# A change to a kernel

A Trainium2 kernel in raw Bass for eight cores. Each change is traced through the code before it is run; then its result is given, and at the end why.

## The inputs

From the reference program:

~~~python
D_MODEL = 1024
BATCH = 8
SEQ = 4096
DEPTH = 2
N_MIXERS = 2
D_FF = 2816
CONV_WIDTH = 31
ATTN_GROUPS = ((128, 1), (512, 4), (2048, 16))
N_GROUPS = len(ATTN_GROUPS)
HEADS_PER_GROUP = 8
HEAD_DIM = 128
QKV_COLS = N_GROUPS * 3 * HEADS_PER_GROUP * HEAD_DIM
ATTN_OUT = HEADS_PER_GROUP * HEAD_DIM
ATTN_BLOCK = 128
NORM_EPS = 1e-6
N_CONV_LAYERS = (DEPTH + N_MIXERS - 1) // N_MIXERS
N_ATTN_LAYERS = DEPTH // N_MIXERS
kernel_name = "hybrid_conformer_conv_dilated_attn_macaron"
def setup_inputs(seed: int = 0) -> dict:
    key = jax.random.key(seed)
    ks = jax.random.split(key, 16)
    nrm = lambda k, shape, scale: jax.random.normal(k, shape, jnp.float32) * scale
    return {
        "x": nrm(ks[0], (BATCH, SEQ, D_MODEL), 1.0),
        "norm_g": 1.0 + nrm(ks[1], (DEPTH, 3, D_MODEL), 0.02),
        "ffn_w_in": nrm(ks[2], (DEPTH, 2, D_MODEL, 2 * D_FF), D_MODEL ** -0.5),
        "ffn_w_out": nrm(ks[3], (DEPTH, 2, D_FF, D_MODEL), D_FF ** -0.5),
        "conv_w_pw1": nrm(ks[4], (N_CONV_LAYERS, D_MODEL, 2 * D_MODEL), D_MODEL ** -0.5),
        "conv_b_pw1": nrm(ks[5], (N_CONV_LAYERS, 2 * D_MODEL), 0.01),
        "conv_w_dw": nrm(ks[6], (N_CONV_LAYERS, CONV_WIDTH, D_MODEL), CONV_WIDTH ** -0.5),
        "conv_b_dw": nrm(ks[7], (N_CONV_LAYERS, D_MODEL), 0.01),
        "conv_norm_g": 1.0 + nrm(ks[8], (N_CONV_LAYERS, D_MODEL), 0.02),
        "conv_w_pw2": nrm(ks[9], (N_CONV_LAYERS, D_MODEL, D_MODEL), D_MODEL ** -0.5),
        "conv_b_pw2": nrm(ks[10], (N_CONV_LAYERS, D_MODEL), 0.01),
        "attn_w_qkv": nrm(ks[11], (N_ATTN_LAYERS, D_MODEL, QKV_COLS), D_MODEL ** -0.5),
        "attn_q_norm": 1.0 + nrm(ks[12], (N_ATTN_LAYERS, N_GROUPS, HEAD_DIM), 0.02),
        "attn_k_norm": 1.0 + nrm(ks[13], (N_ATTN_LAYERS, N_GROUPS, HEAD_DIM), 0.02),
        "attn_w_o": nrm(ks[14], (N_ATTN_LAYERS, ATTN_OUT, D_MODEL), ATTN_OUT ** -0.5),
    }
~~~

## The kernel

This version passes the check below. Parts that the changes do not touch are left out, as marked.

~~~python
import collections
import contextlib
import numpy as np
import concourse.bass as bass
import concourse.mybir as mybir
from concourse.bass_utils import run_bass_kernel_spmd
F32 = mybir.dt.float32
BF16 = mybir.dt.bfloat16
AF = mybir.ActivationFunctionType
ALU = mybir.AluOpType
P = 128
D = 1024
DC = 8
FF = 2816
FC = 22
T = 512
NHEAD = 8
DIL = (1, 4, 16)
# ... lines 19 to 29 left out
STQ = "act"
class Res:
    __slots__ = ("w", "r")
    def __init__(self):
        self.w = None
        self.r = {}
def mkres(n):
    return [Res() for _ in range(n)]
# ... lines 38 to 41 left out
class Prog:
    ENG = ("pe", "act", "dve", "pool", "sp")
    def __init__(self, nc):
        self.nc = nc
        self.sem = {e: nc.alloc_semaphore(name="cs_" + e) for e in self.ENG if e != "sp"}
# ... lines 47 to 51 left out
    def chan(self, name):
        c = Chan(self.nc, f"{name}_{len(self.chans)}")
        self.chans.append(c)
        return c
    def op(self, eng, fn, reads=(), writes=(), inc=True, chan=None, chain=False):
# ... lines 57 to 76 left out
        for k, (s, v) in evs.items():
            if eng != "sp" and s is self.sem[eng]:
# ... lines 79 to 83 left out
            waits.append((s, v))
# ... lines 85 to 96 left out
        self.q[eng].append((waits, fn, incs))
# ... lines 98 to 106 left out
    def barrier(self):
        evs = []
        for e in self.ENG:
            if e != "sp" and self.cnt[e] > 0:
                evs.append((self.sem[e], self.cnt[e]))
        for c in self.chans:
            if c.n > 0:
                evs.append((c.sem, c.n * 16))
        for e in self.ENG:
            waits = []
            for s, v in evs:
                if e != "sp" and s is self.sem[e]:
# ... lines 119 to 122 left out
                waits.append((s, v))
            self.q[e].append((waits, None, None))
# ... lines 125 to 147 left out
        self.res = Res()
class WStream:
    def __init__(self, K, kind, slots, plan):
        self.K = K
        self.kind = kind
# ... lines 153 to 174 left out
    def parts(self, idx):
# ... lines 176 to 179 left out
    def issue(self):
        K = self.K
        pg = K.pg
# ... lines 183 to 201 left out
        parts = self.parts(idx)
        k0, k1 = parts[self.part]
        last = self.part == len(parts) - 1
        w = 256 if self.kind == "A" else 128
        st = K.load_part(self.kind, idx, k0, k1)
# ... lines 207 to 224 left out
class Kern:
    def __init__(self, S=4096):
        self.S = S
        self.NT = S // T
        self.nc = bass.Bass("TRN2", target_bir_lowering=False, dynamic_dma_scratch_size=1024)
        self.pg = Prog(self.nc)
# ... lines 231 to 237 left out
        self.loads = collections.deque()
# ... lines 239 to 248 left out
    def srcA(self, idx):
# ... lines 250 to 257 left out
        if idx < 120:
            g, hh = divmod(idx - 96, 8)
            return self.d_qkv, g * 3072 + hh * 128, g * 3072 + 1024 + hh * 128
        g, pr = divmod(idx - 120, 4)
        c0 = g * 3072 + 2048 + pr * 256
# ... lines 263 to 276 left out
    def load_part(self, kind, idx, k0, k1):
        pg = self.pg
# ... lines 279 to 282 left out
        st, stres, ch = self.stageF[s], self.stage_res[s], self.stage_ch[s]
        if kind == "A":
            src, ca, cb = self.srcA(idx)
# ... lines 286 to 294 left out
        else:
            src, kc, c0 = self.srcB(idx)
# ... lines 297 to 300 left out
    def cast_part(self, out, s, n, sres):
        pg = self.pg
        st, stres = self.stageF[s], self.stage_res[s]
# ... lines 304 to 326 left out
        while k not in ws.done:
# ... lines 328 to 336 left out
    def preconv(self):
# ... lines 338 to 344 left out
        for kind, idx in items:
# ... lines 346 to 351 left out
            for k0 in range(0, kc, pn):
# ... lines 353 to 365 left out
                st, stres = self.stageF[s], self.stage_res[s]
                op("pool", lambda e, ob=ob, st=st, n=n: e.tensor_copy(out=ob, in_=st[:, 0:n]), reads=[stres], writes=[ores])
                yield
                op(STQ, lambda e, ob=ob, scr=scr, k0=k0, k1=k1, w=w: e.dma_start(out=scr[:, k0 * w:k1 * w], in_=ob),
# ... lines 370 to 373 left out
            conv.add(idx)
    def pump(self, n=1):
        while n > 0 and self.bg:
# ... lines 377 to 379 left out
            except StopIteration:
                self.bg.popleft()
    def pump2(self):
        if self.bg2:
            try:
                next(self.bg2[0])
            except StopIteration:
                self.bg2.popleft()
# ... lines 388 to 391 left out
    def drain(self, tag=None):
        while self.bg and (tag is None or any(t == tag for t, _ in self.bg)):
            self.pump(1)
    def bank(self):
        b = self.banks[self.bank_i % self.ring]
        self.bank_i += 1
        return b
    def sbank(self):
        self.sb_i += 1
        return self.banks[6 + self.sb_i % 2]
    def dram_in(self, name, shape, dt=F32):
        return self.nc.dram_tensor(name, list(shape), dt, kind="ExternalInput").ap()
    def build(self):
        nc, pg, S, NT = self.nc, self.pg, self.S, self.NT
        op = pg.op
        self.d_x = self.dram_in("x", [S, D])
# ... lines 408 to 414 stand in the diff
        self.d_win = [win[i] for i in range(4)]
        self.d_wout = [wout[i] for i in range(4)]
        self.d_pw1 = self.dram_in("conv_w_pw1", [D, 2 * D])
        self.d_pw2 = self.dram_in("conv_w_pw2", [D, D])
        self.d_qkv = self.dram_in("attn_w_qkv", [D, 9216])
        self.d_wo = self.dram_in("attn_w_o", [D, D])
        self.d_out = nc.dram_tensor("out", [S, D], F32, kind="ExternalOutput").ap()
        wA = nc.dram_tensor("wA", [NA, P, 2048], BF16).ap()
        wB = nc.dram_tensor("wB", [NB, P, FF], BF16).ap()
        self.wA = [wA[i] for i in range(NA)]
        self.wB = [wB[i] for i in range(NB)]
        self.wA_res = mkres(NA)
        self.wB_res = mkres(NB)
        self.xs = nc.dram_tensor("xs", [NT, P, DC * T], F32).ap()
        self.xs_res = mkres(NT)
        self.qk_s = nc.dram_tensor("qk_s", [3, 2, NHEAD, P, S], BF16).ap()
        self.v_s = nc.dram_tensor("v_s", [3, S, D], BF16).ap()
        self.ao_s = nc.dram_tensor("ao_s", [NHEAD, P, S], BF16).ap()
        dg_s = nc.dram_tensor("dg_s", [16, P, 2304], BF16).ap()
        self.dg_s = [dg_s[c] for c in range(16)]
        self.dgs_res = mkres(16)
        up_d = nc.dram_tensor("up_d", [2, DC, P, 512], BF16).ap()
        hs_d = nc.dram_tensor("hs_d", [2, DC, P, 512], BF16).ap()
        self.up_d = [[up_d[s][c] for c in range(DC)] for s in range(2)]
        self.hs_d = [[hs_d[s][c] for c in range(DC)] for s in range(2)]
        self.up_res = [mkres(DC) for _ in range(2)]
        self.hs_res = [mkres(DC) for _ in range(2)]
        self.att_res = Res()
        self.ao_res = Res()
        with contextlib.ExitStack() as top:
            sb = lambda name, shape, dt: top.enter_context(nc.sbuf_tensor(name, list(shape), dt))
            self.ps = top.enter_context(nc.psum_tensor("bank", [P, 4096], F32))
# ... lines 447 to 450 left out
            self.ident_f = sb("ident_f", [P, P], F32)
            self.ones_b = sb("ones_b", [P, P], BF16)
# ... lines 453 to 496 left out
            with contextlib.ExitStack() as es:
                self.sbp = lambda name, shape, dt: es.enter_context(nc.sbuf_tensor("p1_" + name, list(shape), dt))
# ... lines 499 to 535 left out
            with contextlib.ExitStack() as es:
                self.sbp = lambda name, shape, dt: es.enter_context(nc.sbuf_tensor("p2_" + name, list(shape), dt))
# ... lines 538 to 543 left out
            with contextlib.ExitStack() as es:
                self.sbp = lambda name, shape, dt: es.enter_context(nc.sbuf_tensor("p3_" + name, list(shape), dt))
# ... lines 546 to 578 left out
    def alloc_common(self, ns, ng, nh):
        sbp, pg = self.sbp, self.pg
        self.slotsA = [sbp(f"slotA{i}", [P, 2048], BF16) for i in range(6)]
        self.slotsB = [sbp(f"slotB{i}", [P, FF], BF16) for i in range(3)]
        self.xT = [sbp(f"xT{i}", [P, DC, T], F32) for i in range(ns)]
# ... lines 584 to 608 left out
    def alloc_phase1(self):
        sbp, pg = self.sbp, self.pg
# ... lines 611 to 613 left out
        NU = 32 * UW
# ... lines 615 to 625 left out
        q0 = 2 * NU
# ... lines 627 to 675 left out
    def fetch_x(self, s, i):
        src = self.d_x[i * T:(i + 1) * T, :].rearrange("(p b) d -> p b d", b=4)
# ... lines 678 to 686 left out
        for dc in range(DC):
# ... lines 688 to 705 left out
    def store_out(self, s, i):
        op = self.pg.op
        for tb in range(4):
# ... lines 709 to 723 left out
            dst = self.d_out[i * T:(i + 1) * T, :].rearrange("(p b) d -> b p d", b=4)[tb]
# ... lines 725 to 732 left out
    def stat_chunk(self, a, src, src_res, dc):
# ... lines 734 to 741 left out
        dst, dres = (self.accb[a], self.accb_res[a]) if dc == DC - 1 else (acc, self.acc_res[a])
        op("pool", lambda e: e.tensor_tensor(out=dst[:, :], in0=acc[:, :], in1=sq[:, :], op=ALU.add),
           reads=[self.acc_res[a], self.sq_res[k]], writes=[dres])
    def stat_close(self, a, lead=1, poly=False):
        op = self.pg.op
        for _ in range(lead):
# ... lines 748 to 761 left out
        dst, dres = self.rstd[k], self.rstd_res[k]
# ... lines 763 to 768 left out
        for dc in range(DC):
# ... lines 770 to 779 left out
        for dc in range(DC):
# ... lines 781 to 800 left out
    def ffn_out(self, gs, s, slot, sres, dc):
        op = self.pg.op
        xT, xres = self.xT[s], self.xT_res[s]
# ... lines 804 to 811 left out
    def ffn_pair(self, li, gnext, first=False):
# ... lines 813 to 824 left out
        st = [None, None]
        for s, dc in self.order(DC, 1, 2):
# ... lines 827 to 846 left out
        for dc in range(DC):
# ... lines 848 to 851 left out
    def pw1(self, s, c, slot, sres):
# ... lines 853 to 862 left out
        ui = self.ust_i % 4
# ... lines 864 to 870 left out
    def up_read(self, s, c):
# ... lines 872 to 874 left out
        src = self.up_d[s][c].rearrange("(q k) (p m) -> (k p) q m", q=4, p=4)
# ... lines 876 to 908 left out
    def conv_pair(self):
# ... lines 910 to 912 left out
        for _ in range(4):
            self.load_dg()
        st = []
# ... lines 916 to 990 left out
    def h_write(self, s, c, up):
        dst = self.hs_d[s][c].rearrange("(q k) (p m) -> (k p) q m", q=4, p=4)
# ... lines 993 to 997 left out
    def conv_out(self, s, held):
        op = self.pg.op
        h, h_res = self.h[s], self.h_res[s]
        xT, xres = self.xT[s], self.xT_res[s]
        a = self.new_stat()
        for dc in range(DC):
            if dc % 2 == 0 and s == 0:
                held.append(self.wsA.acquire())
            slot, sres = held[dc // 2]
            sv = slot[:, :].rearrange("p (a c) -> p a c", c=256)
            b = self.bank()
            self.mm8(b, sv, dc % 2, h, h_res, sres)
            op("dve", lambda e, b=b, dc=dc: e.scalar_tensor_tensor(out=xT[:, dc, :], in0=b.t[:, :], scalar=self.vcol[:, dc, 10:11],
                                                                   in1=xT[:, dc, :], op0=ALU.add, op1=ALU.add),
               reads=[b.res, xres[dc], self.c_res], writes=[xres[dc]])
            self.stat_chunk(a, xT[:, dc, :], [xres[dc]], dc)
# ... lines 1014 to 1016 left out
        self.bg.append((("norm", s), self.norm_h(a, s, s, 2, 2 if s == 0 else 1)))
    def qk_unit(self, s, i, g, hh, slot, sres):
# ... lines 1019 to 1022 left out
        bi = self.bank_i % self.ring
        bq, bk = self.bank(), self.bank()
        both = self.ps[:, bi * 512:(bi + 2) * 512]
        self.mm8(bq, sv, 0, h, h_res, sres)
        if self.pend is not None:
# ... lines 1028 to 1035 left out
        def tail():
            o0, o1 = self.banks[6], self.banks[7]
            for w, o in ((0, o0), (1, o1)):
                op("pe", lambda e, w=w, o=o: e.matmul(o.t[:, :], self.ones_b[:, :], sqh[:, w * T:(w + 1) * T], start=True, stop=True),
                   reads=[sqr, self.c_res], writes=[o.res], inc=(w == 1))
            op("act", lambda e: e.activation(out=r2, in_=self.ps[:, 3072:4096], func=AF.Ln, bias=self.epsc[:, 1:2]),
               reads=[o0.res, o1.res, self.c_res], writes=[r2r])
            op("act", lambda e: e.activation(out=r2, in_=r2, func=AF.Exp, scale=-0.5), reads=[r2r], writes=[r2r])
            qi = self.qst_i % 3
            self.qst_i += 1
            for w, b in ((0, bq), (1, bk)):
# ... lines 1047 to 1056 stand in the diff
                op("dve", lambda e, ov=ov, iv=iv, rv=rv, col=col: e.scalar_tensor_tensor(
                    out=ov, in0=iv, scalar=self.qkcol[:, col:col + 1], in1=rv, op0=ALU.mult, op1=ALU.mult),
                   reads=[b.res, r2r, self.c_res], writes=[self.qst_res[qi]])
            dst = self.qk_s[g, :, hh, :, i * T:(i + 1) * T].rearrange("w e t -> e w t")
            self.put_store(lambda: op(
                "sp", lambda e: e.dma_start(out=dst, in_=self.qst[qi].rearrange("e (w t) -> e w t", w=2)),
                reads=[self.qst_res[qi]], chan=self.qst_ch[qi]))
        self.pend = tail
    def put_store(self, f):
        while self.qstores:
            self.qstores.pop(0)()
        self.qstores.append(f)
    def qk_flush(self):
        if self.pend is not None:
            self.pend()
            self.pend = None
    def v_unit(self, h, h_res, i, g, pr, slot, sres):
# ... lines 1074 to 1082 left out
        for t2 in range(2):
            b = self.bank()
            for q in range(2):
                tb = t2 * 2 + q
                for dc in range(DC):
                    op("pe", lambda e, b=b, dc=dc, tb=tb, q=q: e.matmul(
                        b.t[:, q * 256:(q + 1) * 256], rows(dc, tb), sv[:, dc, :],
                        start=(dc == 0), stop=(dc == DC - 1)),
                       reads=[sres, h_res[dc]], writes=[b.res], inc=(dc == DC - 1 and q == 1))
            outv = self.vst[k][:, t2 * 2:t2 * 2 + 2, :]
            inv = b.t[:, :].rearrange("p (q c) -> p q c", c=256)
            op("dve", lambda e, outv=outv, inv=inv: e.tensor_copy(out=outv, in_=inv), reads=[b.res], writes=[self.vst_res[k]])
            self.qk_flush()
        c0 = pr * 256
        def store():
            if g == 2:
                for p in range(4):
                    dst = self.v_s[2].rearrange("(b p i a) c -> p i a b c", b=4, p=4, i=self.NT)[p][i][:, :, c0:c0 + 256]
                    op("sp", lambda e, p=p, dst=dst: e.dma_start(out=dst, in_=self.vst[k][32 * p:32 * p + 32, :, :]),
                       reads=[self.vst_res[k]], chan=self.vst_ch[k], chain=(p > 0))
                return
# ... lines 1104 to 1110 stand in the diff
        self.active = "A"
        held = {}
        units = [(0, g, hh) for g in range(3) for hh in range(NHEAD)] + [(1, g, pr) for g in range(3) for pr in range(4)]
        nxt = i + 2 < self.NT
        n = len(units)
        seq = [(s, k) for s, k in self.order(n, 3) if not (s == 1 and k >= n - NDEF)]
        ha, hb, hc = self.hsel
        owed = 0
        for s, k in seq:
            if k == 0:
                self.drain(("norm", s))
# ... lines 1122 to 1124 left out
            kind, g, u = units[k]
            if k == 12 and nxt:
                self.fetch_x(s, i + 2 + s)
            if kind == 0:
# ... lines 1129 to 1131 left out
            if s == 1:
                self.wsA.release()
                if k == n - NDEF - 1:
                    for _ in range(owed):
                        self.wsA.release()
                    owed = -1
            elif k >= n - NDEF:
# ... lines 1139 to 1142 left out
            if kind == 1 and u == 0 and g == 0 and nxt:
                self.bg.append((("load", s), self.load_x(s, i + 2 + s)))
                if s == 1:
                    self.bg.append((("norm", 0), self.norm_x(0, hc)))
            self.tick(1 if kind == 1 else 0)
        if nxt:
            self.drain()
            self.bg.append((("norm", 1), self.norm_x(1, ha)))
# ... lines 1151 to 1154 left out
        for kind, g, u in units[n - NDEF:]:
            self.defer.append(lambda g=g, u=u: late(g, u))
# ... lines 1157 to 1159 left out
        if not nxt:
            while self.defer:
                self.defer.popleft()()
                self.tick()
        while self.qstores:
            self.qstores.pop(0)()
    def load_a(self, i):
        op = self.pg.op
        s, k = i % 3, i % 2
        op("sp", lambda e: e.dma_start(out=self.xT[s][:, :, :].rearrange("p a t -> p (a t)"), in_=self.xs[i]),
           reads=[self.xs_res[i]], writes=self.xT_res[s], chan=self.ch_xin[s])
        op("sp", lambda e: e.dma_start(out=self.aot[k][:, :, :],
                                       in_=self.ao_s[:, :, i * T:(i + 1) * T].rearrange("h e t -> e h t")),
           reads=[self.ao_res], writes=[self.aot_res[k]], chan=self.ch_ao[k])
# ... lines 1174 to 1176 left out
    def wo(self, i):
        op = self.pg.op
        s, k = i % 3, i % 2
        self.drain(("load", i))
        self.active = "B"
        xT, xres = self.xT[s], self.xT_res[s]
        a = self.new_stat()
        for dc in range(DC):
            slot, sres = self.wsB.acquire()
            sv = slot[:, 0:DC * 128].rearrange("p (a c) -> p a c", c=128)
            b = self.bank()
            for hh in range(NHEAD):
# ... lines 1189 to 1369 stand in the diff
    j = np.arange(P)[:, None]
# ... lines 1371 to 1377 stand in the diff
    for p in range(4):
        rows = slice(p, P, 4)
        tab = np.zeros((32, 32, LAG, 4), np.float32)
        for l in range(LAG):
            for s in range(4):
                lag = 4 * l + s - p
                if 0 <= lag < CW:
                    tab[:, :, l, s] = w_dw[CW - 1 - lag].reshape(32, 32).T
        cst[rows, 0:1152] = tab.reshape(32, 1152)
        cst[rows, 1152:1184] = b_dw.reshape(32, 32).T
        cst[rows, 1184:1216] = norm_g.reshape(32, 32).T
        cst[rows, 1216:1248] = np.eye(32, dtype=np.float32)
        cst[rows, 1248 + p:1376:4] = 1.0
    return cst
def make_in_maps(inputs, n_cores=8, S=4096):
    f = lambda a: np.ascontiguousarray(np.asarray(a, dtype=np.float32))
    ident, mask = host_consts()
    vrow = np.concatenate([
# ... lines 1396 to 1400 left out
    ], axis=0)
    qkn = np.concatenate([f(inputs["attn_q_norm"]).reshape(3, 128), f(inputs["attn_k_norm"]).reshape(3, 128)], axis=0)
    shared = {
        "convtab": conv_table(f(inputs["conv_w_dw"]).reshape(CW, D), f(inputs["conv_b_dw"]).reshape(D), f(inputs["conv_norm_g"]).reshape(D)),
        "vrow": f(vrow), "qkn": f(qkn), "ident": ident, "maskneg": mask,
# ... lines 1406 to 1414 left out
    for c in range(n_cores):
        m = dict(shared)
        m["x"] = np.ascontiguousarray(x[c, :S])
        maps.append(m)
# ... lines 1419 to 1424 left out
    res = run_bass_kernel_spmd(k.nc, maps, core_ids=list(range(8)))
    out = np.stack([np.asarray(r["out"], dtype=np.float32) for r in res.results], axis=0)
    return out
~~~

## The check

Each version is built for the chip and then run in the instruction-level simulator with its race detector on. The run must end, and the outputs must be finite and agree with the reference within bounds. A version can fail by a data race, a semaphore race, a deadlock, NaN or inf, wrong values, a read of memory that it has not written, or a refusal by the build. The simulator fills memory that was never written with NaN and refuses most reads of bytes that still belong to an earlier tile.

## Change 1, to the kernel above

~~~diff
--- before.py
+++ after.py
@@ -408,7 +408,7 @@
         d_vrow = self.dram_in("vrow", [NVR, D])
         d_qkn = self.dram_in("qkn", [6, 128])
         d_ident = self.dram_in("ident", [P, P])
-        self.d_mask = self.dram_in("maskneg", [P, 256])
+        self.d_mask = self.dram_in("maskneg", [P, 1024])
         self.d_ctab = self.dram_in("convtab", [P, 1376])
         win = self.dram_in("ffn_w_in", [4, D, 2 * FF])
         wout = self.dram_in("ffn_w_out", [4, FF, D])
@@ -1047,10 +1047,10 @@
                 col = w * 3 + g
                 ov, iv, rv = self.qst[qi][:, w * T:(w + 1) * T], b.t[:, :], r2[:, w * T:(w + 1) * T]
                 if g == 2:
-                    ov = ov.rearrange("x (b n) -> x n b", b=4)
-                    iv = iv.rearrange("x (n b) -> x n b", b=4)
-                    rv = rv.rearrange("x (n b) -> x n b", b=4)
-                elif g == 0:
+                    ov = ov.rearrange("x (b n) -> x b n", b=4)
+                    iv = iv.rearrange("x (n b) -> x b n", b=4)
+                    rv = rv.rearrange("x (n b) -> x b n", b=4)
+                elif g == 0 and w == 1:
                     ov = ov.rearrange("x (m p) -> x p m", p=4)
                     iv = iv.rearrange("x (p m) -> x p m", p=4)
                     rv = rv.rearrange("x (p m) -> x p m", p=4)
@@ -1104,7 +1104,7 @@
             if g == 0:
                 dst = self.v_s[0, i * T:(i + 1) * T, c0:c0 + 256].rearrange("(m p) c -> m p c", p=4)
             else:
-                dst = self.v_s[1].rearrange("(p i m) c -> i m p c", p=4, i=self.NT)[i][:, :, c0:c0 + 256]
+                dst = self.v_s[1, i * T:(i + 1) * T, c0:c0 + 256].rearrange("(p m) c -> m p c", p=4)
             op("sp", lambda e: e.dma_start(out=dst, in_=self.vst[k]), reads=[self.vst_res[k]], chan=self.vst_ch[k])
         self.put_store(store)
     def qkv_pair(self, i):
@@ -1189,181 +1189,253 @@
                 op("pe", lambda e, b=b, sv=sv, hh=hh: e.matmul(b.t[:, :], sv[:, hh, :], self.aot[k][:, hh, :],
                                                                start=(hh == 0), stop=(hh == NHEAD - 1)),
                    reads=[sres, self.aot_res[k]], writes=[b.res], inc=(hh == NHEAD - 1))
-            op("dve", lambda e, b=b, dc=dc: e.tensor_tensor(out=xT[:, dc, :], in0=b.t[:, :], in1=xT[:, dc, :], op=ALU.add),
+            xv = xT[:, dc, :].rearrange("x (p a b) -> x p a b", p=4, a=32)
+            bv = b.t[:, :].rearrange("x (b p a) -> x p a b", b=4, p=4)
+            op("dve", lambda e, xv=xv, bv=bv: e.tensor_tensor(out=xv, in0=bv, in1=xv, op=ALU.add),
                reads=[b.res, xres[dc]], writes=[xres[dc]])
             self.stat_chunk(a, xT[:, dc, :], [xres[dc]], dc)
             self.wsB.release()
             self.tick()
         self.bg.appendleft((("norm", s), self.norm_h(a, s, k, 5, 2)))
     def attention(self):
-        nc, pg, S = self.nc, self.pg, self.S
+        pg, S, NT = self.pg, self.S, self.NT
         op = pg.op
         sbp = self.sbp
+        NB4 = 4
+        NBLK = S // 128
+        CC = S // 4
+        SC = float(np.sqrt(128.0))
         self.ident_b = sbp("ident_b", [P, P], BF16)
-        self.mask_b = sbp("mask_b", [P, 256], BF16)
-        maskf = sbp("maskf", [P, 256], F32)
+        mask_b = sbp("mask_b", [P, 2, 512], BF16)
+        maskf = sbp("maskf", [P, 1024], F32)
         r_m = Res()
+        kraw = sbp("kraw", [P, S], BF16)
+        kraw_res = mkres(4)
+        ch_kr = [pg.chan(f"kraw{c}") for c in range(4)]
+        qs = [sbp(f"qs{i}", [P, S], BF16) for i in range(NB4)]
+        ks = [sbp(f"ks{i}", [P, S], BF16) for i in range(NB4)]
+        vs = [sbp(f"vs{i}", [P, NBLK, P], BF16) for i in range(NB4)]
+        q_res = [mkres(4) for _ in range(NB4)]
+        k_res = [mkres(4) for _ in range(NB4)]
+        v_res = [mkres(4) for _ in range(NB4)]
+        ch_q = [[pg.chan(f"qs{i}_{c}") for c in range(4)] for i in range(NB4)]
+        ch_k = [[pg.chan(f"ks{i}_{c}") for c in range(4)] for i in range(NB4)]
+        ch_v = [[pg.chan(f"vs{i}_{c}") for c in range(4)] for i in range(NB4)]
+        Pt = [sbp(f"Pt{g}", [P, 12, 256], BF16) for g in range(3)]
+        Pt_res = [mkres(12) for _ in range(3)]
+        oacc = sbp("oacc", [P, S], F32)
+        lacc = sbp("lacc", [P, S], F32)
+        oacc_res, lacc_res = mkres(NT), mkres(NT)
+        ot = [sbp(f"ot{i}", [P, T], F32) for i in range(3)]
+        lt = [sbp(f"lt{i}", [P, T], F32) for i in range(3)]
+        aost = [sbp(f"aost{i}", [P, T], BF16) for i in range(3)]
+        ot_res, lt_res, aost_res = mkres(3), mkres(3), mkres(3)
+        ch_ao = [pg.chan(f"aost{i}") for i in range(3)]
+        GO = (2, 0, 1)
+        def load(j, c):
+            if j >= 3 * NHEAD:
+                return
+            hh, g = j // 3, GO[j % 3]
+            bi = j % NB4
+            cs = slice(c * CC, (c + 1) * CC)
+            if g == 2:
+                op("sp", lambda e: e.dma_start(out=kraw[:, cs], in_=self.qk_s[g, 1, hh][:, cs]),
+                   reads=[self.att_res], writes=[kraw_res[c]], chan=ch_kr[c])
+                op("pool", lambda e: e.tensor_copy(
+                    out=ks[bi][:, :].rearrange("p (r i a) -> p r i a", r=16, i=NT)[:, :, 2 * c:2 * c + 2, :],
+                    in_=kraw[:, cs].rearrange("p (i r a) -> p r i a", r=16, i=2)),
+                   reads=[kraw_res[c]], writes=[k_res[bi][c]])
+            else:
+                op("sp", lambda e: e.dma_start(out=ks[bi][:, cs], in_=self.qk_s[g, 1, hh][:, cs]),
+                   reads=[self.att_res], writes=[k_res[bi][c]], chan=ch_k[bi][c])
+            op("sp", lambda e: e.dma_start(out=qs[bi][:, cs], in_=self.qk_s[g, 0, hh][:, cs]),
+               reads=[self.att_res], writes=[q_res[bi][c]], chan=ch_q[bi][c])
+            src = self.v_s[g, cs, hh * 128:(hh + 1) * 128].rearrange("(kb p) e -> p kb e", p=P)
+            op("sp", lambda e: e.dma_start(out=vs[bi][:, c * 8:c * 8 + 8, :], in_=src),
+               reads=[self.att_res], writes=[v_res[bi][c]], chan=ch_v[bi][c])
+        for j in range(NB4):
+            for c in range(4):
+                load(j, c)
         op("sp", lambda e: e.dma_start(out=maskf[:, :], in_=self.d_mask), writes=[r_m], chan=pg.chan("mask"))
-        op("pool", lambda e: e.tensor_copy(out=self.ident_b[:, :], in_=self.ident_f[:, :]), reads=[self.c_res], writes=[self.c_res])
-        op("pool", lambda e: e.tensor_copy(out=self.mask_b[:, :], in_=maskf[:, :]), reads=[r_m], writes=[self.c_res])
-        NBLK = S // 128
-        kraw = sbp("kraw", [P, S], BF16)
-        kraw_res = Res()
-        ch_kr = pg.chan("kraw")
-        NBUF = 3
-        qs = [sbp(f"qs{i}", [P, S], BF16) for i in range(NBUF)]
-        ks = [sbp(f"ks{i}", [P, S], BF16) for i in range(NBUF)]
-        vs = [sbp(f"vs{i}", [P, NBLK, P], BF16) for i in range(NBUF)]
-        qs_res, ks_res, vs_res = mkres(NBUF), mkres(NBUF), mkres(NBUF)
-        ch_q = [pg.chan(f"qs{i}") for i in range(NBUF)]
-        ch_k = [pg.chan(f"ks{i}") for i in range(NBUF)]
-        ch_v = [pg.chan(f"vs{i}") for i in range(NBUF)]
-        Pt = sbp("Pt", [P, NBLK, 256], BF16)
-        Pt_res = mkres(NBLK)
-        oaccs = [sbp(f"oacc{i}", [P, S], F32) for i in range(2)]
-        laccs = [sbp(f"lacc{i}", [P, S], F32) for i in range(2)]
-        oacc_ress, lacc_ress = mkres(2), mkres(2)
-        pend_ao = None
-        aost = sbp("aost", [P, S], BF16)
-        aost_res = Res()
-        ch_ao = pg.chan("aost")
-        SC = float(np.sqrt(128.0))
-        iters = [(hh, g) for hh in range(NHEAD) for g in range(3)]
-        def loads(it):
-            hh, g = iters[it]
-            d = DIL[g]
-            nb = (S // d) // 128
-            bi = it % NBUF
-            op("sp", lambda e, bi=bi, g=g, hh=hh: e.dma_start(out=qs[bi][:, :], in_=self.qk_s[g, 0, hh]),
-               reads=[self.att_res], writes=[qs_res[bi]], chan=ch_q[bi])
-            if g < 2:
-                op("sp", lambda e, bi=bi, g=g, hh=hh: e.dma_start(out=ks[bi][:, :], in_=self.qk_s[g, 1, hh]),
-                   reads=[self.att_res], writes=[ks_res[bi]], chan=ch_k[bi])
+        op("dve", lambda e: e.tensor_copy(out=self.ident_b[:, :], in_=self.ident_f[:, :]), reads=[self.c_res], writes=[self.c_res])
+        op("dve", lambda e: e.tensor_copy(out=mask_b[:, :, :].rearrange("x k c -> x (k c)"), in_=maskf[:, :]),
+           reads=[r_m], writes=[self.c_res])
+        def close(b, kind, parts, cols, dst, res):
+            for n, (lhs, rhs, out, rd) in enumerate(parts):
+                op("pe", lambda e, lhs=lhs, rhs=rhs, out=out, n=n: e.matmul(out, lhs, rhs, start=(n == 0), stop=False),
+                   reads=rd, writes=[b.res], inc=False)
+            if cols is None:
+                mv = mask_b[:, kind, 0:512].rearrange("x (k two c) -> x k two c", k=2, two=2)[:, :, 0, :]
+                bv = b.t[:, 0:256].rearrange("x (k c) -> x k c", k=2)
             else:
-                op("sp", lambda e, g=g, hh=hh: e.dma_start(out=kraw[:, :], in_=self.qk_s[g, 1, hh]),
-                   reads=[self.att_res], writes=[kraw_res], chan=ch_kr)
-                op("pool", lambda e, bi=bi: e.tensor_copy(out=ks[bi][:, :].rearrange("p (r i a) -> p r i a", r=16, i=self.NT),
-                                                          in_=kraw[:, :].rearrange("p (i r a) -> p r i a", r=16, i=self.NT)),
-                   reads=[kraw_res], writes=[ks_res[bi]])
-            for r in range(d):
-                src = self.v_s[g, r * nb * 128:(r + 1) * nb * 128, hh * 128:(hh + 1) * 128].rearrange("(kb p) e -> p kb e", p=P)
-                op("sp", lambda e, bi=bi, src=src, r=r, nb=nb: e.dma_start(out=vs[bi][:, r * nb:(r + 1) * nb, :], in_=src),
-                   reads=[self.att_res], writes=[vs_res[bi]], chan=ch_v[bi], chain=(r > 0))
-        def block(t, g, r, n, nq):
-            if g == 0:
-                return t[:, n * 128:(n + nq) * 128]
-            if g == 1:
-                return t[:, n * T:(n + nq) * T].rearrange("x (j c) -> x j c", j=nq)[:, :, r * 128:r * 128 + 128]
-            return t[:, n * 4 * T:(n + nq) * 4 * T].rearrange("x (j c) -> x j c", j=4 * nq)[:, :, r * 32:r * 32 + 32]
-        def accum(t, g, r, n0, nn):
-            if g == 0:
-                i = n0 // 4
-                return t[:, i * T:(i + 1) * T].rearrange("x (p m) -> x p m", p=4)
-            if g == 1:
-                return t[:, n0 * T:(n0 + nn) * T].rearrange("x (n c) -> x n c", n=nn)[:, :, r * 128:r * 128 + 128]
-            b, p = divmod(r, 4)
-            return t[:, :].rearrange("x (n p a b) -> x n p a b", p=4, a=32, b=4)[:, :, p, :, b]
-        def bview(bt, g, nn):
-            if g == 0:
-                return bt[:, :].rearrange("x (m p) -> x p m", p=4)
-            if g == 1:
-                return bt[:, 0:nn * 128].rearrange("x (n c) -> x n c", n=nn)
-            return bt[:, 0:nn * 128].rearrange("x (n a) -> x n a", a=32)
-        loads(0)
-        loads(1)
-        it = 0
-        for hh in range(NHEAD):
-            oacc, lacc = oaccs[hh % 2], laccs[hh % 2]
-            oacc_res, lacc_res = oacc_ress[hh % 2], lacc_ress[hh % 2]
-            for g in range(3):
-                d = DIL[g]
-                L = S // d
-                nb = L // 128
-                bi = it % NBUF
-                if it + 2 < len(iters):
-                    loads(it + 2)
-                it += 1
-                def scores(r, n0):
-                    for kb in range(n0, min(n0 + 4, nb)):
-                        nq = 2 if kb < nb - 1 else 1
-                        blk = r * nb + kb
-                        b = self.bank()
-                        kap = ks[bi][:, blk * 128:(blk + 1) * 128] if g == 2 else block(ks[bi], g, r, kb, 1)
-                        qap = block(qs[bi], g, r, kb, nq)
-                        op("pe", lambda e, b=b, kap=kap, qap=qap, nq=nq: e.matmul(b.t[:, 0:128 * nq], kap, qap, start=True, stop=False),
-                           reads=[ks_res[bi], qs_res[bi]], writes=[b.res], inc=False)
-                        op("pe", lambda e, b=b, nq=nq: e.matmul(b.t[:, 0:128 * nq], self.ident_b[:, :], self.mask_b[:, 0:128 * nq],
-                                                                start=False, stop=True),
-                           reads=[self.c_res], writes=[b.res])
-                        op("act", lambda e, b=b, blk=blk, nq=nq: e.activation(out=Pt[:, blk, 0:128 * nq], in_=b.t[:, 0:128 * nq],
-                                                                             func=AF.Exp, scale=SC),
-                           reads=[b.res], writes=[Pt_res[blk]])
-                def pv(r, n0):
-                    nn = min(4, nb - n0)
-                    bo, bl = self.bank(), self.bank()
-                    blk0 = r * nb + n0
-                    for n in range(n0, n0 + nn):
-                        blk = r * nb + n
-                        o = bo.t[:, (n - n0) * 128:(n - n0 + 1) * 128]
-                        last = (n == n0 + nn - 1)
-                        if n > 0:
-                            op("pe", lambda e, o=o, bi=bi, blk=blk: e.matmul(o, vs[bi][:, blk - 1, :], Pt[:, blk - 1, 128:256],
-                                                                             start=True, stop=False),
-                               reads=[vs_res[bi], Pt_res[blk - 1]], writes=[bo.res], inc=False)
-                        op("pe", lambda e, o=o, bi=bi, blk=blk, n=n: e.matmul(o, vs[bi][:, blk, :], Pt[:, blk, 0:128],
-                                                                              start=(n == 0), stop=True),
-                           reads=[vs_res[bi], Pt_res[blk]], writes=[bo.res], inc=last)
-                    if n0 == 0:
-                        op("pe", lambda e, bl=bl, blk0=blk0: e.matmul(bl.t[:, 0:128], self.ones_b[:, :], Pt[:, blk0, 0:128],
-                                                                      start=True, stop=True),
-                           reads=[Pt_res[blk0], self.c_res], writes=[bl.res], inc=(nn == 1))
-                        if nn > 1:
-                            op("pe", lambda e, bl=bl, blk0=blk0, nn=nn: e.matmul(bl.t[:, 128:nn * 128], self.ones_b[:, :],
-                                                                                 Pt[:, blk0 + 1:blk0 + nn, 0:128], start=True, stop=False),
-                               reads=[Pt_res[blk0 + q] for q in range(1, nn)], writes=[bl.res], inc=False)
-                            op("pe", lambda e, bl=bl, blk0=blk0, nn=nn: e.matmul(bl.t[:, 128:nn * 128], self.ones_b[:, :],
-                                                                                 Pt[:, blk0:blk0 + nn - 1, 128:256], start=False, stop=True),
-                               reads=[Pt_res[blk0 + q] for q in range(0, nn - 1)], writes=[bl.res])
+                mv, bv = mask_b[:, kind, 0:cols], b.t[:, 0:cols]
+            op("pe", lambda e: e.matmul(bv, self.ident_b[:, :], mv, start=False, stop=True), reads=[self.c_res], writes=[b.res])
+            op("act", lambda e: e.activation(out=dst, in_=bv, func=AF.Exp, scale=SC), reads=[b.res], writes=res)
+        def scores_g(hh, u, z):
+            bi = (3 * hh) % NB4
+            for s in range(2):
+                r = 2 * u + s
+                b = self.bank()
+                qv = qs[bi][:, :].rearrange("x (j c) -> x j c", j=NT)[:, :, r * 32:r * 32 + 32]
+                kv = [ks[bi][:, (2 * r + kb) * 128:(2 * r + kb + 1) * 128] for kb in range(2)]
+                rd = k_res[bi] + q_res[bi]
+                parts = [(kv[0], qv, b.t[:, 0:256].rearrange("x (j c) -> x j c", j=NT), rd),
+                         (kv[1], qv[:, NT // 2:, :], b.t[:, 256:384].rearrange("x (j c) -> x j c", j=NT // 2), rd)]
+                sl = z * 4 + 2 * s
+                close(b, 0, parts, 384, Pt[2][:, sl:sl + 2, :].rearrange("x k c -> x (k c)")[:, 0:384], Pt_res[2][sl:sl + 2])
+        def pv_g(hh, u, z):
+            bi = (3 * hh) % NB4
+            bo, bl = self.bank(), self.bank()
+            pt, pr = Pt[2], Pt_res[2]
+            mm = []
+            for s in range(2):
+                blk, sl = 4 * u + 2 * s, z * 4 + 2 * s
+                o = bo.t[:, s * 256:(s + 1) * 256]
+                mm.append((o[:, 0:128], vs[bi][:, blk, :], pt[:, sl, 0:128], [pr[sl]]))
+                mm.append((o[:, 128:256], vs[bi][:, blk, :], pt[:, sl, 128:256], [pr[sl]]))
+                mm.append((o[:, 128:256], vs[bi][:, blk + 1, :], pt[:, sl + 1, 0:128], [pr[sl + 1]]))
+            ml = [(bl.t[:, :].rearrange("x (k c) -> x k c", k=4), pt[:, z * 4:z * 4 + 4, 0:128], pr[z * 4:z * 4 + 4]),
+                  (bl.t[:, :].rearrange("x (s k c) -> x s k c", s=2, k=2)[:, :, 1, :],
+                   pt[:, z * 4:z * 4 + 4, :].rearrange("x (s k) c -> x s k c", k=2)[:, :, 0, 128:256], pr[z * 4:z * 4 + 4])]
+            accum(bo, mm, [v_res[bi][u // 2]])
+            accum(bl, [(o, self.ones_b[:, :], r, rd) for o, r, rd in ml], [self.c_res])
+            ov = oacc[:, :].rearrange("x (n r a) -> x n r a", n=NT, r=16)[:, :, 2 * u:2 * u + 2, :]
+            lv = lacc[:, :].rearrange("x (n r a) -> x n r a", n=NT, r=16)[:, :, 2 * u:2 * u + 2, :]
+            bov = bo.t[:, :].rearrange("x (s n a) -> x n s a", s=2, n=NT)
+            blv = bl.t[:, :].rearrange("x (s n a) -> x n s a", s=2, n=NT)
+            op("dve", lambda e: e.tensor_copy(out=ov, in_=bov), reads=[bo.res], writes=oacc_res)
+            if u % 2:
+                op("act", lambda e: e.activation(out=lv, in_=blv, func=AF.Identity), reads=[bl.res], writes=lacc_res)
+            else:
+                op("dve", lambda e: e.tensor_copy(out=lv, in_=blv), reads=[bl.res], writes=lacc_res)
+        def accum(b, mm, rd):
+            for n, (o, lhs, rhs, rr) in enumerate(mm):
+                op("pe", lambda e, o=o, lhs=lhs, rhs=rhs, n=n: e.matmul(o, lhs, rhs, start=(n == 0), stop=(n == len(mm) - 1)),
+                   reads=list(rr) + rd, writes=[b.res], inc=(n == len(mm) - 1))
+        def scores_t(hh, i):
+            b0, b1 = (3 * hh + 1) % NB4, (3 * hh + 2) % NB4
+            z = (i % 3) * 4
+            last = i == NT - 1
+            cn = (min(i + 1, NT - 1)) // 2
+            q0 = qs[b0][:, i * T:(i + 1) * T].rearrange("x (p n m) -> x n p m", p=4, n=4)
+            rd0 = [k_res[b0][i // 2], q_res[b0][i // 2], q_res[b0][cn]]
+            rd1 = [k_res[b1][i // 2], q_res[b1][i // 2], q_res[b1][cn]]
+            for jj in range(2):
+                b = self.bank()
+                parts = []
+                cols = 512
+                for n in (2 * jj, 2 * jj + 1):
+                    kb = 4 * i + n
+                    kv = ks[b0][:, kb * 128:(kb + 1) * 128]
+                    c0 = (n - 2 * jj) * 256
+                    if n < 3:
+                        parts.append((kv, q0[:, n:n + 2], b.t[:, c0:c0 + 256].rearrange("x (n p m) -> x n p m", n=2, p=4), rd0))
+                        continue
+                    parts.append((kv, q0[:, 3], b.t[:, c0:c0 + 128].rearrange("x (p m) -> x p m", p=4), rd0))
+                    if last:
+                        cols = 384
                     else:
-                        op("pe", lambda e, bl=bl, blk0=blk0, nn=nn: e.matmul(bl.t[:, 0:nn * 128], self.ones_b[:, :],
-                                                                             Pt[:, blk0:blk0 + nn, 0:128], start=True, stop=False),
-                           reads=[Pt_res[blk0 + q] for q in range(nn)], writes=[bl.res], inc=False)
-                        op("pe", lambda e, bl=bl, blk0=blk0, nn=nn: e.matmul(bl.t[:, 0:nn * 128], self.ones_b[:, :],
-                                                                             Pt[:, blk0 - 1:blk0 + nn - 1, 128:256], start=False, stop=True),
-                           reads=[Pt_res[blk0 - 1 + q] for q in range(nn)], writes=[bl.res])
-                    ov = accum(oacc, g, r, n0, nn)
-                    lv = accum(lacc, g, r, n0, nn)
-                    bov = bview(bo.t, g, nn)
-                    blv = bview(bl.t, g, nn)
-                    if g == 0:
-                        op("dve", lambda e, ov=ov, bov=bov: e.tensor_copy(out=ov, in_=bov),
-                           reads=[bo.res], writes=[oacc_res])
-                        op("act", lambda e, lv=lv, blv=blv: e.activation(out=lv, in_=blv, func=AF.Identity),
-                           reads=[bl.res], writes=[lacc_res])
-                    else:
-                        op("dve", lambda e, ov=ov, bov=bov: e.tensor_tensor(out=ov, in0=bov, in1=ov, op=ALU.add),
-                           reads=[bo.res, oacc_res], writes=[oacc_res])
-                        op("dve", lambda e, lv=lv, blv=blv: e.tensor_tensor(out=lv, in0=blv, in1=lv, op=ALU.add),
-                           reads=[bl.res, lacc_res], writes=[lacc_res])
-                units = [(r, n0) for r in range(d) for n0 in range(0, nb, 4)]
-                scores(*units[0])
-                for ui, u in enumerate(units):
-                    if ui + 1 < len(units):
-                        scores(*units[ui + 1])
-                    pv(*u)
-                if g == 0 and pend_ao is not None:
-                    pend_ao()
-                    pend_ao = None
-            def fin(hh=hh, oacc=oacc, lacc=lacc, oacc_res=oacc_res, lacc_res=lacc_res):
-                op("act", lambda e: e.activation(out=lacc[:, :], in_=lacc[:, :], func=AF.Ln), reads=[lacc_res], writes=[lacc_res])
-                op("act", lambda e: e.activation(out=lacc[:, :], in_=lacc[:, :], func=AF.Exp, scale=-1.0),
-                   reads=[lacc_res], writes=[lacc_res])
-                op("dve", lambda e: e.tensor_tensor(out=aost[:, :], in0=oacc[:, :], in1=lacc[:, :], op=ALU.mult),
-                   reads=[oacc_res, lacc_res], writes=[aost_res])
-                op(STQ, lambda e: e.dma_start(out=self.ao_s[hh], in_=aost[:, :]),
-                   reads=[aost_res], writes=[self.ao_res], chan=ch_ao)
-            pend_ao = fin
-        pend_ao()
+                        q1 = qs[b0][:, (i + 1) * T:(i + 2) * T].rearrange("x (p n m) -> x n p m", p=4, n=4)
+                        parts.append((kv, q1[:, 0], b.t[:, c0 + 128:c0 + 256].rearrange("x (p m) -> x p m", p=4), rd0))
+                sl = z + 2 * jj
+                close(b, 1, parts, cols, Pt[0][:, sl:sl + 2, :].rearrange("x k c -> x (k c)")[:, 0:cols], Pt_res[0][sl:sl + 2])
+            for jj in range(2):
+                b = self.bank()
+                parts = []
+                for p in (2 * jj, 2 * jj + 1):
+                    kv = ks[b1][:, i * T + p * 128:i * T + (p + 1) * 128]
+                    qv = qs[b1][:, :].rearrange("x (j c) -> x j c", j=NT)[:, i:i + (1 if last else 2), p * 128:(p + 1) * 128]
+                    w = 128 if last else 256
+                    c0 = (p - 2 * jj) * w
+                    parts.append((kv, qv, b.t[:, c0:c0 + w].rearrange("x (j c) -> x j c", c=128), rd1))
+                sl = z + 2 * jj
+                if last:
+                    close(b, 0, parts, None, Pt[1][:, sl:sl + 2, 0:128], Pt_res[1][sl:sl + 2])
+                else:
+                    close(b, 0, parts, 512, Pt[1][:, sl:sl + 2, :].rearrange("x k c -> x (k c)"), Pt_res[1][sl:sl + 2])
+        def pv_t(hh, i):
+            b0, b1 = (3 * hh + 1) % NB4, (3 * hh + 2) % NB4
+            bo, bl = self.bank(), self.bank()
+            z, y = (i % 3) * 4, ((i - 1) % 3) * 4
+            c, cp = i // 2, max(i - 1, 0) // 2
+            ov = bo.t[:, :].rearrange("x (p n m) -> x n p m", p=4, n=4)
+            lv = bl.t[:, :].rearrange("x (p n m) -> x n p m", p=4, n=4)
+            P0, P1, R0, R1 = Pt[0], Pt[1], Pt_res[0], Pt_res[1]
+            pm = lambda v: v.rearrange("x (p m) -> x p m", p=4)
+            npm = lambda v: v.rearrange("x n (p m) -> x n p m", p=4)
+            mm = []
+            for n in range(4):
+                kb = 4 * i + n
+                if kb > 0:
+                    sl = z + n - 1 if n else y + 3
+                    mm.append((ov[:, n], vs[b0][:, kb - 1, :], pm(P0[:, sl, 128:256]), [R0[sl]]))
+                mm.append((ov[:, n], vs[b0][:, kb, :], pm(P0[:, z + n, 0:128]), [R0[z + n]]))
+            for p in range(4):
+                o = bo.t[:, p * 128:(p + 1) * 128]
+                if i > 0:
+                    mm.append((o, vs[b1][:, 4 * (i - 1) + p, :], P1[:, y + p, 128:256], [R1[y + p]]))
+                mm.append((o, vs[b1][:, 4 * i + p, :], P1[:, z + p, 0:128], [R1[z + p]]))
+            accum(bo, mm, [v_res[b0][c], v_res[b0][cp], v_res[b1][c], v_res[b1][cp]])
+            ml = [(lv, npm(P0[:, z:z + 4, 0:128]), R0[z:z + 4])]
+            if i > 0 and z > 0:
+                ml.append((lv, npm(P0[:, z - 1:z + 3, 128:256]), R0[z - 1:z + 3]))
+            else:
+                ml.append((lv[:, 1:4], npm(P0[:, z:z + 3, 128:256]), R0[z:z + 3]))
+                if i > 0:
+                    ml.append((lv[:, 0], pm(P0[:, y + 3, 128:256]), [R0[y + 3]]))
+            b4 = bl.t[:, :].rearrange("x (k c) -> x k c", k=4)
+            ml.append((b4, P1[:, z:z + 4, 0:128], R1[z:z + 4]))
+            if i > 0:
+                ml.append((b4, P1[:, y:y + 4, 128:256], R1[y:y + 4]))
+            accum(bl, [(o, self.ones_b[:, :], r, rd) for o, r, rd in ml], [self.c_res])
+            k = i % 3
+            by = lambda t: t.rearrange("x (p a b) -> x b p a", p=4, a=32)
+            st = lambda t: t.rearrange("x (b p a) -> x b p a", b=4, p=4)
+            cs = slice(i * T, (i + 1) * T)
+            op("dve", lambda e: e.tensor_tensor(out=st(lt[k][:, :]), in0=by(bl.t[:, :]), in1=st(lacc[:, cs]), op=ALU.add),
+               reads=[bl.res, lacc_res[i]], writes=[lt_res[k]])
+            op("dve", lambda e: e.tensor_tensor(out=st(ot[k][:, :]), in0=by(bo.t[:, :]), in1=st(oacc[:, cs]), op=ALU.add),
+               reads=[bo.res, oacc_res[i]], writes=[ot_res[k]])
+            def fin():
+                op("act", lambda e: e.activation(out=lt[k][:, :], in_=lt[k][:, :], func=AF.Ln), reads=[lt_res[k]], writes=[lt_res[k]])
+                op("act", lambda e: e.activation(out=lt[k][:, :], in_=lt[k][:, :], func=AF.Exp, scale=-1.0),
+                   reads=[lt_res[k]], writes=[lt_res[k]])
+                op("pool", lambda e: e.tensor_tensor(out=aost[k][:, :], in0=ot[k][:, :], in1=lt[k][:, :], op=ALU.mult),
+                   reads=[ot_res[k], lt_res[k]], writes=[aost_res[k]])
+            def put():
+                op("sp", lambda e: e.dma_start(out=self.ao_s[hh][:, cs], in_=aost[k][:, :]), reads=[aost_res[k]], chan=ch_ao[k])
+            fins.append(fin)
+            puts.append(put)
+        fins, puts = collections.deque(), collections.deque()
+        units = [(hh, kind, u) for hh in range(NHEAD) for kind in "gt" for u in range(8)]
+        def scores(n):
+            hh, kind, u = units[n]
+            if kind == "g":
+                scores_g(hh, u, n % 3)
+            else:
+                scores_t(hh, u)
+        scores(0)
+        for n, (hh, kind, u) in enumerate(units):
+            if n + 1 < len(units):
+                scores(n + 1)
+            if fins:
+                fins.popleft()()
+            if kind == "g":
+                pv_g(hh, u, n % 3)
+                if u == 7:
+                    for c in range(4):
+                        load(3 * hh + 4, c)
+            else:
+                pv_t(hh, u)
+                for c in ((u - 2) // 2,) if u in (2, 4, 6) else (3,) if u == 7 else ():
+                    load(3 * hh + 5, c)
+                    load(3 * hh + 6, c)
+            if len(puts) > 2 or (puts and kind == "g"):
+                puts.popleft()()
+        while fins:
+            fins.popleft()()
+        while puts:
+            puts.popleft()()
 _CACHE = {}
 def host_consts():
     ident = np.eye(P, dtype=np.float32)
@@ -1371,7 +1443,9 @@
     i = np.arange(P)[None, :]
     cur = np.where(i >= j, 0.0, NEG)
     prev = np.where(j >= i, 0.0, NEG)
-    mask = np.concatenate([cur, prev], axis=1).astype(np.float32)
+    perm = [4 * m + p for p in range(4) for m in range(32)]
+    nat = [cur, prev, cur, prev]
+    mask = np.concatenate(nat + [h[:, perm] for h in nat], axis=1).astype(np.float32)
     return ident, mask
 def conv_table(w_dw, b_dw, norm_g):
     cst = np.zeros((P, 1376), np.float32)
~~~

### Trace

1. Hunks in order.
   - `d_mask` widens to [P, 1024].
   - `qk_unit`: g=2 gets a new loop order, and g=0 is reordered only for `w == 1` (K).
   - `store` for g=1: rows become `(p m)` within tile i of `v_s[1]`.
   - `wo`: the add reads PSUM as `(b p a)` and xT as `(p a b)`.
   - `attention` is rewritten. It has four buffers each of `qs`/`ks`/`vs`, with Res and channels per chunk c of 1024 columns; `Pt` per group with 12 slots; one `oacc`/`lacc`; three-deep `ot`/`lt`/`aost`; and unit kinds "g" (g=2) and "t" (g=0 and 1).
   - `host_consts`: eight mask blocks, four natural and four permuted.

2. Layout of Q and K. The g=0 K rearrangement sends raw column p·128+m to token 4m+p.
   - For g=2, `(n b)` to `(b n)` keeps the old mapping. Raw p·128+4a+b goes to b·128+p·32+a, which is residue r=4b+p at r·32+a. `scores_g` reads `r * 32:r * 32 + 32` of each tile, which agrees.
   - Q of g=0 stays raw. `q0` as `(p n m)` gives block n with queries ordered (p, m), in-block index 4m+p. `perm = [4 * m + p for p in range(4) for m in range(32)]` permutes the mask columns the same way. Consistent.

3. V. g=1 rows are now i·512+p·128+m, so `vs` block 4i+p holds residue p of tile i. `pv_t` uses `vs[b1][:, 4 * i + p, :]`. g=2 keeps rows (b p i a), that is r·256 onward, so blocks 2r and 2r+1. `pv_g` takes 4u+2s with r=2u+s, which matches.

4. Do the PSUM flags survive several parts in one bank? `close` starts only part 0, and the mask matmul has start=False.
   - In `scores_g` the parts are 0:256 and 256:384, and the mask covers 384. The PSUM page of the Trainium skill says a first matmul clears the bits of the whole bank on its quadrants, and later ones overwrite where the bit is clear. So part 1 overwrites and the mask adds.
   - In the last "t" unit, jj=1 for g=0 uses 256+128=384 columns. For g=1, `cols is None` picks the two current masks over 0:256. Covered.
   - `pv_t` with i=0: ov[:,0] starts, and each later block overwrites and then accumulates. The sums bank starts with all 512 columns. Sound.

5. `Pt` slots. `scores(n + 1)` precedes `pv(n)`. With i=3: z=0, y=8, and scores(4) writes slots 4..7, last read by `pv_t(2)`, already queued. For z=0 the `y + 3` branch replaces z-1. For i=7, slot z+3's second half is unwritten in this round and is not read. No fault.

6. Buffer rotation at hh=0. Jobs j=0..3 go to buffers 0..3 at the start. "g" uses buffer 0, and "t" uses b0=1 (j=1, g=0) and b1=2 (j=2, g=1). After "g" u=7, `load(3 * hh + 4, c)` puts j=4 into buffer 0. `scores_g` listed every chunk (`rd = k_res[bi] + q_res[bi]`), so that overwrite waits for all of its readers.

7. Loads inside "t": u=2 gives c=0, u=4 gives c=1, u=6 gives c=2, and u=7 gives c=3. Each calls load(5, c) and load(6, c). j=5 has bi=1 and g=1: K columns c·1024 onward, contiguous. At u=2, columns 0..1023 (tiles 0 and 1) are free, since `pv_t(3)` reads V of tiles 2 and 3 and `scores_t(4)` reads tile 4 and queries 4 and 5. Safe.

8. Is j=6 equally confined to its chunk? j=6 has bi = 6 % 4 = 2 and g = GO[0] = 2. Its K goes through `kraw`, then Pool copies to `ks[bi][:, :].rearrange("p (r i a) -> p r i a", r=16, i=NT)[:, :, 2 * c:2 * c + 2, :]`. For c=0 that is columns r·256+0..63 for r=0..15: 0..63, 256..319, ..., 2048..2111, ..., 3840..3903. The write touches the whole row, although only `k_res[bi][c]`, chunk 0, is declared.

9. Who still needs `ks[2]` at u=2? It is b1 for hh=0, holding g=1 keys read by `kv = ks[b1][:, i * T + p * 128:i * T + (p + 1) * 128]`. At loop u=2, scores for tiles 0..3 have been queued and tiles 4..7 have not. `scores_t(4)` reads columns 2048..2559, of which the copy replaces 2048..2111 and 2304..2367.

10. Is any of that ordered?
    - The copy waits on `kraw_res[0]` and the users of `k_res[2][0]`, namely scores of tiles 0 and 1.
    - Scores of tile 3 may be saved by an accident: load(5, 0)'s `vs` DMA sits earlier on the SP queue and waits for `pv_t(2)`, which follows scores 3 on PE, so the kraw DMA issues later.
    - Tile 4 has no such cover. `rd1` names `k_res[b1][2]`, `q_res[b1][2]` and `q_res[b1][2]`, none of which the Pool copy touches. Its other waits are on banks, released by Act and DVE work on earlier units.
    - Could those lead back to Pool? DVE waits on Pool through `lt_res`/`ot_res`, but the first multiply behind the copy in the Pool queue is the `fin` of tile 2, popped at u=3 after `scores(4)` has been emitted. DVE's wait for it comes at the write of lt[2] in `pv_t(5)`, after scores 4. So PE's read and Pool's write are unordered in both directions.

11. The later tiles fare no better. At tiles 6 or 7 too, if the read came after the copy, the bytes read would belong to head 2's g=2 keys, so scores would also be wrong. At u=4 and u=6, load(6, 1) and load(6, 2) repeat this at columns r·256+64.. and r·256+128... The pattern recurs while 3·hh+6 < 24.

12. Remaining places.
    - `put` stores `ao_s` without writing `ao_res`, so phase 3 relies on a barrier between phases. Those lines are left out, and `qk_s` stores with `att_res` have the same shape; undecided here.
    - Pool's `aost` multiply reads and writes SBUF only. The PSUM reads are on Act and DVE.
    - `wo`: `ao_s` columns are now `(b p a)` (`st` in `pv_t`), and `bv` reads them as `x p a b` into raw xT columns p·128+4a+b. Consistent.
    - Attention's SBUF grows by about 5.5 KiB against the old 170 KiB. The persistent tiles are not printed, so no total can be formed. Channels rise by 44, and the total is likewise not printed.

13. Weighing. The certain fault is the scattered Pool copy into `ks[b1]` under a chunk Res meant for contiguous columns, while PE still has tiles 4 to 7 of g=1 to read. With the race detector on, the unordered Pool write and PE read at head 0 should be met before any comparison of values. Wrong values would be the consequence behind it. A build refusal over space is a smaller possibility. The forecast is a data race on `ks[2]`.

Verdict before the run: it fails with a data race (chance of passing: 4 in 100).

### Result

The version failed with a data race.

~~~text
RaceCondition: Single-core race (core 0)
WRITE(p2_ks2) without proper synchronization with prior op READ(p2_ks2) which is PE instruction #23603, but this WRITE is only synchronized with PE instructions through #23591.
Prior Instruction I-46922 :  PE Matmult out=[dt.float32@bank_set+1024:[[4096, 128], [1, 256]]] in=[dt.bfloat16@p2_qs2_set+2048:[[4096, 128], [512, 2], [1, 128]], dt.bfloat16@p2_ks2_set+2048:[[4096, 128], [1, 128]]] start_tensor_calc=True stop_tensor_calc=False tile_size=(128, 128) tile_position=(0, 0) 
Current Instruction I-52372 :  PL TensorCopy out=[dt.bfloat16@p2_ks2_set:[[4096, 128], [256, 16], [1, 64]]] in=[dt.bfloat16@p2_kraw_set:[[4096, 128], [32, 16], [512, 2], [1, 32]]]  update:S[cs_pool]++1
~~~

## Trying a fix

Steps 8 to 10 found it: the Pool write of 16 runs of 64 (step 256) is `load(6, 0)`'s copy into `ks[2]`; PE read #23603 at +2048 is tile 4's. The copy needs every `k_res` chunk and a place after tile 7's scores.

~~~diff
--- before.py
+++ after.py
@@ -1245,5 +1245,5 @@
                     out=ks[bi][:, :].rearrange("p (r i a) -> p r i a", r=16, i=NT)[:, :, 2 * c:2 * c + 2, :],
                     in_=kraw[:, cs].rearrange("p (i r a) -> p r i a", r=16, i=2)),
-                   reads=[kraw_res[c]], writes=[k_res[bi][c]])
+                   reads=[kraw_res[c]], writes=k_res[bi])
             else:
                 op("sp", lambda e: e.dma_start(out=ks[bi][:, cs], in_=self.qk_s[g, 1, hh][:, cs]),
@@ -1430,5 +1430,7 @@
                 for c in ((u - 2) // 2,) if u in (2, 4, 6) else (3,) if u == 7 else ():
                     load(3 * hh + 5, c)
-                    load(3 * hh + 6, c)
+                if u == 7:
+                    for c in range(4):
+                        load(3 * hh + 6, c)
             if len(puts) > 2 or (puts and kind == "g"):
                 puts.popleft()()
~~~

At u=7 all g=1 scores of the head are emitted, so copies that claim all four chunks wait for them and replace no key still needed. Job 3·hh+6 serves head hh+2, so it is still early enough. Every wait points to earlier program order, so no deadlock, and no space is added. The run reached phase 2, so space fits; remaining risks are a hidden value fault in the new layout or ordering between phases. Chance of passing: 83 in 100.

The patched version passed the check.

The pass confirms that the late copies claiming all four chunks cure the race; the patched version was not run on a chip. "needs every `k_res` chunk" is too strong: with the move, `load(5, 3)`'s V load, ahead on SP, already waits for `pv_t(7)`. Neither hunk ran alone. The patch gives up spreading the g=2 job's K, Q and V loads over u=2, 4 and 6.

## Why change 1 failed

A Res protects only what its users agree it stands for. Here its other users take `k_res[bi][c]` as 1024 contiguous columns, while the copy's `(r i a)` view reaches into all four chunks. Before the change one `ks_res[bi]` stood for the whole buffer, and `loads(it + 2)` with three buffers refilled one whose scores had all been emitted. Declaring all four chunks at u=2 would not have been enough: the copy precedes `scores_t(4)` in program order, so tile 4's scores would have waited for it and then read keys it had replaced. The copy also has to come after the last scores of the old keys. A chip could give wrong scores: the Trainium skill's overview calls unsynchronised concurrent access to one memory a real hazard.

The trace in hindsight. The forecast was right, and steps 8 to 10 decided it. Step 8's "The write touches the whole row" is false: 16 × 64 = 1024 of 4096 columns, spread along it, as its own ranges show. Step 11's repeat at u=6 is false: `scores(n + 1)` queues `scores_t(7)` before `load(6, 2)`, and the V load of `load(5, 2)`, ahead of the `kraw` load on SP, waits for `pv_t(6)`, which follows `scores_t(7)` on PE. The repeat at u=4 stands, with tiles 6 and 7 still to be read. The message says nothing of step 11's later tiles. Step 12's doubt over `ao_res` rested on left-out lines; the patched version keeps that `put`, so the simulator accepted it there. The patch allocates nothing, so its pass also answers step 12's space and channel doubts for the build.

To carry over. When one tracking object per tile is split into one per chunk, compare the columns that each access really touches with the chunks it declares, above all where its view permutes or strides the free axis. Then see that a refill comes after every read of the old data in all the chunks it touches.
